# A change to a kernel

A Trainium2 kernel in Tile for eight cores. Each change is traced through the code before it is run; then its result is given, and at the end why.

## The inputs

From the reference program:

~~~python
D_MODEL = 2048
BATCH = 1
SEQ = 256
DEPTH = 1
GRID_W = 64
MEM_LEN = 256
ATT_HEAD_DIM = 128
ATT_WIDTH = D_MODEL // 2
ATT_HEADS = ATT_WIDTH // ATT_HEAD_DIM
ATT_KV_HEADS = 2
Q_BLOCK = 128
ROPE_THETA = 10000.0
ML_WIDTH = D_MODEL - ATT_WIDTH
ML_HEADS = 4
ML_V_DIM = ML_WIDTH // ML_HEADS
ML_QK_DIM = ML_V_DIM // 2
ML_CHUNK = 64
MIX_WIDTH = ATT_WIDTH + ML_WIDTH
IN_SPLITS = (ATT_WIDTH, ATT_KV_HEADS * ATT_HEAD_DIM, ATT_KV_HEADS * ATT_HEAD_DIM,
             ML_HEADS * ML_QK_DIM, ML_HEADS * ML_QK_DIM, ML_WIDTH, ML_WIDTH,
             2 * ML_HEADS, 2 * ML_HEADS)
IN_TOTAL = sum(IN_SPLITS)
XA_HEADS = 4
XA_HEAD_DIM = D_MODEL // XA_HEADS
PEER_HEADS = 8
PEER_NKEYS = 128
PEER_EXPERTS = PEER_NKEYS * PEER_NKEYS
PEER_TOPK = 16
PEER_QDIM = 256
PEER_BLOCK = 128
ALPHA = (2.0 * DEPTH) ** 0.25
BETA = (8.0 * DEPTH) ** -0.25
LN_EPS = 1e-5
RMS_EPS = 1e-6
kernel_name = "hybrid_attn_mlstm_peer_encoder"
_first_inputs = setup_float32
~~~

## The kernel

This version passes the check below. Parts that the changes do not touch are left out, as marked.

~~~python
import numpy as np
import concourse.bass as bass
from concourse import mybir
ACT = mybir.ActivationFunctionType
ALU = mybir.AluOpType
AX = mybir.AxisListType
BF = mybir.dt.bfloat16
F32 = mybir.dt.float32
U32 = mybir.dt.uint32
ALPHA = float(2.0 ** 0.25)
RG = [list(range(8))]
_dump = None
# ... lines 13 to 56 left out
def kernel(tc, ins, outs):
    nc = tc.nc
    V, S, G, T, D = nc.vector, nc.scalar, nc.gpsimd, nc.tensor, nc.sync
    out = outs[0]
    def dump(name, ap):
        if _dump is not None:
            _dump(nc, name, ap)
# ... lines 64 to 71 stand in the diff
            t = psm.tile([128, 512], F32, tag="mm", name="mm")
            return t
        def trp():
            return pst.tile([128, 4, 128], BF, tag="tr", name="tr")
        cur = [32768]
        def et(name, shape, dt=F32):
            n = 1
            for d_ in shape[1:]:
                n *= d_
            n = (n * (2 if dt == BF else 4) + 31) // 32 * 32
            t = big.tile(shape, dt, name=name, offset=cur[0])
            cur[0] += n
            assert cur[0] <= 65536
            return t
        class Ring:
            def __init__(self, name, shape, dt, n):
                self.ts = [et("%s%d" % (name, i), shape, dt) for i in range(n)]
# ... lines 89 to 92 left out
        E0 = 65536
        W0 = E0 + 49152
        S0, S1, S2, S3, S4, S5, S7 = 131584, 139776, 147968, 156160, 164352, 172544, 180800
# ... lines 96 to 100 left out
        cse = et("cse", [128, cnp.shape[1] - nlate])
        def C(k, lo=0, hi=None):
            o, w = co[k]
            hi = w if hi is None else hi
# ... lines 105 to 118 stand in the diff
        gb = sm.tile([128, 16], BF, name="gb")
        A_.dma_start(out=gb[:, 0:8], in_=ins["b_igate"][0].rearrange("a b -> (a b)").unsqueeze(0).to_broadcast([128, 8]))
        A_.dma_start(out=gb[:, 8:16], in_=ins["b_fgate"][0].rearrange("a b -> (a b)").unsqueeze(0).to_broadcast([128, 8]))
        A_.dma_start(out=cse[:], in_=cdram[:, nlate:])
        qkn = sm.tile([128, 2, 128], BF, name="qkn")
        A_.dma_start(out=qkn[:, 0, :], in_=ins["att_q_norm"][0:1, :].to_broadcast([128, 128]))
        A_.dma_start(out=qkn[:, 1, :], in_=ins["att_k_norm"][0:1, :].to_broadcast([128, 128]))
        prow = sm.tile([72, 128], BF, name="prow")
        for n, k in enumerate(["ln1_g", "ln1_b", "ln2_g", "ln2_b"]):
            A_.dma_start(out=prow[16 * n:16 * n + 16, :], in_=ins[k][0, :].rearrange("(c p) -> c p", p=128))
        A_.dma_start(out=prow[64:72, :], in_=ins["ml_norm"][0, :].rearrange("(c p) -> c p", p=128))
        wslice(w_att[:, :, 0:128], pid * 128, 128)
        wslice(w_att[:, :, 128:256], 1024 + (pid // 4) * 128, 128)
# ... lines 132 to 168 stand in the diff
        V.tensor_copy(out=iotab[:], in_=C("iota"))
        selb = sm.tile([128, 64], BF, name="selb")
        V.tensor_copy(out=selb[:], in_=C("sel"))
        onesf = sm.tile([128, 128], F32, name="onesf")
        V.memset(onesf[:], 1.0)
        onesb = sm.tile([128, 128], BF, name="onesb")
        V.memset(onesb[:], 1.0)
        eps5 = sm.tile([128, 1], F32, name="eps5")
# ... lines 177 to 193 stand in the diff
        dgR = Ring("dg", [128, 2, 2, 128], F32, 1)
        daR = Ring("da", [128, 256], F32, 2)
        WtR = Ring("Wt", [128, 256], BF, 4)
        hmR = Ring("hm", [128, 256], F32, 2)
        jkR = Ring("jk", [128, 256], BF, 2)
        mlbR = Ring("mlb", [128, 128], BF, 2)
# ... lines 200 to 205 stand in the diff
        gi = et("gi", [128, 2, 2])
        pgt = mm()
        for j in range(2):
            for k in range(16):
                T.matmul(pgt[:, 16 * j:16 * j + 16], lhsT=xT[:, k, j * 128:(j + 1) * 128], rhs=w_g[:, k, :], start=(k == 0), stop=(k == 15))
        V.tensor_tensor(out=gall[:], in0=pgt[:, 0:32].rearrange("p (j g) -> p j g", j=2), in1=gb[:].unsqueeze(1).to_broadcast([128, 2, 16]), op=ALU.add)
        V.tensor_copy(out=gi[:], in_=gall[:, :, bass.ds(hd, 2, step=4)])
        V.tensor_copy(out=lsg[:], in_=gall[:, :, bass.ds(hd + 8, 2, step=4)])
        V.scalar_tensor_tensor(out=lse[:], in0=lsg[:], scalar=-1.0, in1=lsg[:], op0=ALU.mult, op1=ALU.max)
# ... lines 215 to 220 stand in the diff
        for (j, d, terms) in seqs:
            o = pf[:, 2 * j + d:2 * j + d + 1]
            for n, (w, jj) in enumerate(terms):
                T.matmul(o, lhsT=(C(w) if w else onesf[:]), rhs=lf(jj, d), start=(n == 0), stop=(n == len(terms) - 1))
        Fc = tile_tmp("Fc", [128, 2, 2])
        V.tensor_copy(out=Fc[:], in_=pf[:, 0:4].rearrange("p (a b) -> p a b", a=2))
        gg = tile_tmp("gg", [128, 2, 2])
        V.tensor_tensor(out=gg[:], in0=gi[:], in1=Fc[:], op=ALU.subtract)
        dg = dgR()
# ... lines 230 to 235 stand in the diff
        cm = tile_tmp("cm", [128, 2, 2])
        junk = tile_tmp("junk", [128, 256])
        for j in range(2):
            for d in range(2):
                if d == 0:
                    lo, hi, mk = (0, 128, C("mf", 128, 256)) if j == 0 else (0, 256, C("mf"))
                else:
                    lo, hi, mk = (0, 256, C("mb")) if j == 0 else (128, 256, C("mb", 0, 128))
                V.tensor_tensor_reduce(out=junk[:, 0:hi - lo], in0=grow[:, d * 256 + lo:d * 256 + hi], in1=mk,
                                       scale=1.0, scalar=0.0, op0=ALU.add, op1=ALU.max, accum_out=cm[:, j, d:d + 1])
        flo = tile_tmp("flo", [128, 2, 2])
        V.tensor_tensor(out=flo[:], in0=Fc[:], in1=cm[:], op=ALU.add)
        S.activation(out=flo[:], in_=flo[:], func=ACT.Exp, scale=-1.0)
        dg2 = dgR()
# ... lines 250 to 271 stand in the diff
            for a in range(2):
                V.scalar_tensor_tensor(out=qk[:, j, a, :], in0=pa[j][:, a * 128:(a + 1) * 128], scalar=ssq[:, 2 * j + a:2 * j + a + 1],
                                       in1=qkn[:, a, :], op0=ALU.mult, op1=ALU.mult)
        rot = et("rot", [128, 2, 2, 128], F32)
        qkb = et("qkb", [128, 2, 2, 128], BF)
        aT = [et("aqT", [128, 2, 128], BF), et("akT", [128, 2, 128], BF)]
        for j in range(2):
            cosj = C("cos", j * 128, (j + 1) * 128)
            sinj = C("sin", j * 128, (j + 1) * 128)
            qv = qk[:, j].rearrange("p a (h r f) -> p a h r f", h=2, r=2)
            rv = rot[:, j].rearrange("p a (h r f) -> p a h r f", h=2, r=2)
            sv = sinj.rearrange("p (h r f) -> p h r f", h=2, r=2)
            for r in range(2):
                V.tensor_tensor(out=rv[:, :, :, r, :], in0=qv[:, :, :, 1 - r, :],
# ... lines 286 to 301 stand in the diff
            V.reduce_max(out=nmax[:, j:j + 1], in_=ps[:, 0:256], axis=AX.X)
            V.tensor_scalar(out=nmax[:, j:j + 1], in0=nmax[:, j:j + 1], scalar1=-sc_att, scalar2=None, op0=ALU.mult)
            pr = prR()
            S.activation(out=pr[:], in_=ps[:, 0:256], func=ACT.Exp, scale=sc_att, bias=nmax[:, j:j + 1], accum_out=rsum[:, j:j + 1])
# ... lines 306 to 344 stand in the diff
        Wt = {}
        for d, sc, lo, hi, mk in [(0, 0, 0, 256, C("mb")), (0, 1, 128, 256, C("mb", 0, 128)),
                                  (1, 0, 0, 128, C("mf", 128, 256)), (1, 1, 0, 256, C("mf"))]:
            da = daR()
            V.tensor_tensor(out=da[:, lo:hi], in0=mk, in1=crow[:, d * 256 + lo:d * 256 + hi], op=ALU.subtract)
            S.activation(out=da[:, lo:hi], in_=da[:, lo:hi], func=ACT.Exp, bias=gg[:, sc, d:d + 1])
# ... lines 351 to 356 stand in the diff
            for d in range(2):
                p = mm()
                scs = [0, 1] if (d == 0) == (j == 1) else [j]
                for n, sc in enumerate(scs):
                    T.matmul(p[:, 0:257], lhsT=Wt[(d, sc)][:, j * 128:(j + 1) * 128], rhs=vaug[:, sc, 0:257],
# ... lines 362 to 366 left out
        msq = tile_tmp("msq", [128, 2])
        mlp = trp()
        for j in range(2):
            hm = hmR()
            V.tensor_scalar(out=hm[:], in0=pn[(j, 0)][:, 0:256], scalar1=rden[:, j, 0:1], scalar2=None, op0=ALU.mult)
            V.scalar_tensor_tensor(out=hm[:], in0=pn[(j, 1)][:, 0:256], scalar=rden[:, j, 1:2], in1=hm[:], op0=ALU.mult, op1=ALU.add)
            jk = jkR()
            S.activation(out=jk[:], in_=hm[:], func=ACT.Square, accum_out=msq[:, j:j + 1])
# ... lines 375 to 381 stand in the diff
        with tc.collective(replica_groups=RG, shared_outs=[cat[:]], sems=2) as cc:
            for a in range(2):
# ... lines 384 to 389 stand in the diff
            sq = sm.tile([128, 2, 256], BF, name="sq" + name, tag="r1", bufs=2)
            V.tensor_tensor(out=sq[:], in0=zs[:], in1=zs[:], op=ALU.mult)
            pz = mm()
            for a, src in enumerate((zs, sq)):
                for m in range(2):
                    T.matmul(pz[0:1, a * 256:(a + 1) * 256], lhsT=onesb[:, 0:1], rhs=src[:, m, :], start=(m == 0), stop=(m == 1))
            stp = sm.tile([1, 512], F32, name="stp" + name, tag="stp")
            V.tensor_copy(out=stp[:], in_=pz[0:1, :])
            with tc.collective(replica_groups=RG, shared_outs=[zT[:], st8[:]], sems=2) as cc:
                n0 = cc.remote_dma_broadcast_einops(zT[:], zs[:].rearrange("p a b -> p (a b)"), remote_sem=cc.sems[0], repeat="R p f -> S p R f")
                n1 = cc.remote_dma_broadcast_einops(st8[:], stp[:], remote_sem=cc.sems[1], repeat="R p f -> S (R p) f")
                cc.wait_inc(cc.sems[0], n0, acquire=[zT[:]])
                cc.wait_inc(cc.sems[1], n1, acquire=[st8[:]])
            return zT[:].rearrange("p r (m t) -> p (r m) t", m=2), st8
        def col_stats(st8, name):
            pc = mm()
# ... lines 406 to 412 left out
            V.tensor_tensor(out=cs[:, :, 3:4], in0=cs[:, :, 3:4], in1=cs[:, :, 0:1], op=ALU.add)
            S.activation(out=cs[:, :, 1:2], in_=cs[:, :, 3:4], func=ACT.Ln, scale=-1.0, bias=eps5[:])
            S.activation(out=cs[:, :, 1:2], in_=cs[:, :, 1:2], func=ACT.Exp, scale=-0.5)
            return cs
        def row_stats(st8, name, dt):
            pr_ = mm()
            T.matmul(pr_[:], lhsT=onesf[0:8, :], rhs=st8[:], start=True, stop=True)
            rs = bt("rs1", [128, 2, 256], S1 + 4096, F32) if name == "1" else sm.tile([128, 2, 256], dt, name="rs" + name)
# ... lines 421 to 424 left out
            V.scalar_tensor_tensor(out=vr[:], in0=pr_[:, 256:512], scalar=1.0 / 2048, in1=vr[:], op0=ALU.mult, op1=ALU.subtract)
            S.activation(out=vr[:], in_=vr[:], func=ACT.Ln, bias=eps5[:])
            S.activation(out=rs[:, 1, :], in_=vr[:], func=ACT.Exp, scale=-0.5)
# ... lines 428 to 466 stand in the diff
            T.matmul(p[:, 0:256], lhsT=onesb[:], rhs=PZ[:, k, 0:256], start=(k == 0), stop=(k == 15))
# ... lines 468 to 509 stand in the diff
        cs1 = col_stats(st81, "1")
        st = sm.tile([128, 4], F32, name="st1")
        V.tensor_copy(out=st[:], in_=cs1[:, bass.ds(half, 1), :].rearrange("p a b -> p (a b)"))
        sx = sm.tile([128, 256], F32, name="sx", tag="mfr")
        V.scalar_tensor_tensor(out=sx[:], in0=c12[:, 0, :], scalar=st[:, 2:3], in1=px[:, 0:256], op0=ALU.mult, op1=ALU.add)
        V.scalar_tensor_tensor(out=sx[:], in0=sx[:], scalar=st[:, 1:2], in1=c12[:, 1, :], op0=ALU.mult, op1=ALU.add)
        xm = sm.tile([128, 2], F32, name="xm")
        V.reduce_max(out=xm[:, 0:1], in_=sx[:], axis=AX.X)
        V.tensor_scalar(out=xm[:, 0:1], in0=xm[:, 0:1], scalar1=-1.0, scalar2=None, op0=ALU.mult)
        S.activation(out=sx[:], in_=sx[:], func=ACT.Exp, bias=xm[:, 0:1], accum_out=xm[:, 1:2])
# ... lines 520 to 525 stand in the diff
        pxs = sm.tile([128, 256], BF, name="pxs")
        V.tensor_copy(out=pxs[:], in_=tp[:, 0:2, :].rearrange("p a b -> p (a b)"))
        pxT = bt("pxT", [128, 8, 256], E0 + 28672)
        with tc.collective(replica_groups=RG, shared_outs=[pxT[:]], sems=1) as cc:
            (r,) = cc.sems
            n = cc.remote_dma_broadcast_einops(pxT[:], pxs[:], remote_sem=r, repeat="R p f -> S p R f")
            cc.wait_inc(r, n, acquire=[pxT[:]])
        rs1 = row_stats(st81, "1", F32)
        ax1 = bt("ax1", [128, 2, 256], S1 + 2048, F32)
        V.tensor_tensor(out=ax1[:], in0=z1s[:], in1=rs1[:, 0, :].unsqueeze(1).to_broadcast([128, 2, 256]), op=ALU.subtract)
        V.tensor_tensor(out=ax1[:], in0=ax1[:], in1=rs1[:, 1, :].unsqueeze(1).to_broadcast([128, 2, 256]), op=ALU.mult)
        for m in range(2):
            V.tensor_scalar(out=ax1[:, m, :], in0=ax1[:, m, :], scalar1=g1o[:, m:m + 1], scalar2=g1o[:, 2 + m:3 + m], op0=ALU.mult, op1=ALU.add)
        z2s = bt("z2s", [128, 2, 256], 0)
        p = mm()
        for m in range(2):
            for h in range(4):
                for mc in range(2):
                    T.matmul(p[:, m * 256:(m + 1) * 256], lhsT=Vp[:, 2 * h + mc, m * 128:(m + 1) * 128],
                             rhs=pxT[:, 2 * h:2 * h + 2, mc * 128:(mc + 1) * 128], start=(h == 0 and mc == 0), stop=(h == 3 and mc == 1))
            V.tensor_tensor(out=z2s[:, m, :], in0=ax1[:, m, :], in1=p[:, m * 256:(m + 1) * 256], op=ALU.add)
        dump("z2s", z2s[:])
        z2v, st82 = send_z(z2s, S2, "2")
# ... lines 549 to 556 stand in the diff
            for k in range(16):
                T.matmul(p[:, 0:256], lhsT=z2v[:, k, j * 128:(j + 1) * 128], rhs=Wp[:, k, :], start=(k == 0), stop=(k == 15))
            pss.append(p)
        rs2 = row_stats(st82, "2", BF)
        cs2 = col_stats(st82, "2")
        x2T = bt("x2T", [128, 16, 256], S3)
        for k4 in range(4):
            xv = x2T[:, 4 * k4:4 * k4 + 4, :]
            V.tensor_tensor(out=xv, in0=z2v[:, 4 * k4:4 * k4 + 4, :], in1=rs2[:, 0, :].unsqueeze(1).to_broadcast([128, 4, 256]), op=ALU.subtract)
            V.tensor_tensor(out=xv, in0=xv, in1=rs2[:, 1, :].unsqueeze(1).to_broadcast([128, 4, 256]), op=ALU.mult)
            for k in range(4 * k4, 4 * k4 + 4):
                S.activation(out=x2T[:, k, :], in_=x2T[:, k, :], func=ACT.Identity, scale=lnT[:, 32 + k:33 + k], bias=lnT[:, 48 + k:49 + k])
        x2o = sm.tile([128, 16, 32], BF, name="x2o")
        V.tensor_scalar(out=x2o[:], in0=x2T[:, :, bass.ds(pid * 32, 32)], scalar1=ALPHA, scalar2=None, op0=ALU.mult)
        iotaE = bt("iotaE", [128, 128, 32], E0 + 16384)
        G.tensor_copy(out=iotaE[:], in_=iotab[:].unsqueeze(2).to_broadcast([128, 128, 32]))
        pack = sm.tile([128, 2, 48], BF, name="pack")
        for j in range(2):
            gcur = [E0 + j * 8192 // 2]
            def gt(name, shape, dt=F32):
                n = 4
                for d_ in shape[1:]:
# ... lines 579 to 609 left out
            S.activation(out=gx[:, 0:16], in_=bs[:], func=ACT.Exp, bias=gx[:, 16:17], accum_out=gx[:, 17:18])
# ... lines 611 to 620 left out
            for c in range(2):
                eq = bt("eq%d%d" % (j, c), [128, 16, 16], E0 + 8192 + 2048 + 1024 * (2 * j + c), F32)
                X = V
                X.tensor_tensor(out=eq[:], in0=abf[:, c, :].unsqueeze(2).to_broadcast([128, 16, 16]),
                                in1=C("iota", 0, 16).unsqueeze(1).to_broadcast([128, 16, 16]), op=ALU.is_equal)
                X.tensor_tensor(out=eq[:], in0=eq[:], in1=tif[:, c, :].unsqueeze(1).to_broadcast([128, 16, 16]), op=ALU.mult)
# ... lines 627 to 632 stand in the diff
        pks = sm.tile([48, 256], BF, name="pks")
        V.tensor_copy(out=pks[:], in_=tp[0:48, 0:2, :].rearrange("p a b -> p (a b)"))
        ijg = sm.tile([128, 3, 32], BF, name="ijg")
        with tc.collective(replica_groups=RG, shared_outs=[ijg[:]], sems=1) as cc:
            (r,) = cc.sems
            n = 0
# ... lines 639 to 644 stand in the diff
        bc = lambda y, lo, hi: ijg[:, y, :].unsqueeze(1).to_broadcast([128, hi - lo, 32])
        V.tensor_tensor(out=OI[:], in0=iotaE[:], in1=bc(0, 0, 128), op=ALU.is_equal)
        V.tensor_tensor(out=OI[:], in0=OI[:], in1=bc(2, 0, 128), op=ALU.mult)
        V.tensor_tensor(out=OJ[:], in0=iotaE[:], in1=bc(1, 0, 128), op=ALU.is_equal)
        for t4 in range(8):
            pg = mm()
# ... lines 651 to 654 left out
            S.activation(out=gv, in_=pg[:].rearrange("p (t i) -> p t i", t=4), func=ACT.Copy)
        Gr = bt("Gr", [128, 8, 512], E0 + 8192)
        with tc.collective(replica_groups=RG, shared_outs=[Gr[:]], sems=1) as cc:
            (r,) = cc.sems
# ... lines 659 to 675 stand in the diff
            A_.dma_start(out=l3[32 * q:32 * q + 32, 1, :], in_=ins["ln3_b"][0:1, q * 512:(q + 1) * 512].to_broadcast([32, 512]))
        for i in range(16):
            V.tensor_tensor(out=aTt[:, i].rearrange("p b s q -> p s b q"), in0=Hg[:, i, :].rearrange("p (s b q) -> p s b q", s=8, b=2),
                            in1=Gr[:, :, i * 32:(i + 1) * 32].rearrange("p s (b q) -> p s b q", b=2), op=ALU.mult)
        dump("aTt", aTt[:].rearrange("p i b s q -> p i (b s q)"))
        pfin = mm()
        rcv = []
        for db in range(4):
            part = bt("part%d" % db, [128, 2, 512], S3 + 2048 * db, BF)
            for b in range(2):
                p = mm()
                for i in range(16):
                    T.matmul(p[:], lhsT=aTt[:, i, b].rearrange("p s q -> p (s q)"), rhs=vsl[(db, i)], start=(i == 0), stop=(i == 15))
                if b == 0:
                    S.activation(out=part[:, b, :], in_=p[:], func=ACT.Copy)
                else:
                    V.tensor_copy(out=part[:, b, :], in_=p[:])
            rc = bt("rc%d" % db, [128, 2, 512], S2 + 2048 * db)
            with tc.collective(replica_groups=RG, shared_outs=[rc[:]], sems=1) as cc:
                (r,) = cc.sems
                n = cc.remote_dma_broadcast_einops(rc[:], part[:], remote_sem=r, rearrange="R (S q) b c -> S (R q) b c")
                cc.wait_inc(r, n, acquire=[rc[:]])
            rcv.append(rc)
        for db in range(4):
# ... lines 700 to 707 left out
        V.bn_stats(out=bn[:], in_=pfin[:])
        mv = sm.tile([128, 4], F32, name="mv")
        V.bn_aggr(out=mv[:, 0:2], in_=bn[:])
        V.tensor_tensor(out=mv[:, 2:3], in0=mv[:, 0:1], in1=mv[:, 0:1], op=ALU.mult)
        V.tensor_tensor(out=mv[:, 1:2], in0=mv[:, 1:2], in1=mv[:, 2:3], op=ALU.add)
# ... lines 713 to 715 left out
        V.tensor_copy(out=f3[:, 0:2], in_=pz[:, 0:2])
        V.tensor_tensor(out=f3[:, 2:3], in0=f3[:, 0:1], in1=f3[:, 0:1], op=ALU.mult)
        V.tensor_tensor(out=f3[:, 1:2], in0=f3[:, 1:2], in1=f3[:, 2:3], op=ALU.subtract)
        S.activation(out=f3[:, 1:2], in_=f3[:, 1:2], func=ACT.Ln, bias=eps5[:])
        S.activation(out=f3[:, 1:2], in_=f3[:, 1:2], func=ACT.Exp, scale=-0.5)
        fo = bt("fo", [128, 512], S4, F32)
        V.tensor_scalar(out=fo[:], in0=pfin[:], scalar1=f3[:, 0:1], scalar2=f3[:, 1:2], op0=ALU.subtract, op1=ALU.mult)
        V.tensor_tensor(out=fo[:], in0=fo[:], in1=l3[:, 0, :], op=ALU.mult)
        fob = bt("fob", [128, 512], S4 + 2048, BF)
        V.tensor_tensor(out=fob[:], in0=fo[:], in1=l3[:, 1, :], op=ALU.add)
        fr = bt("fr", [128, 2, 8, 256], 0)
        with tc.collective(replica_groups=RG, shared_outs=[fr[:]], sems=2) as cc:
            for a in range(2):
                n = cc.remote_dma_broadcast_einops(fr[:, a], fob[:, a * 256:(a + 1) * 256], remote_sem=cc.sems[a], repeat="R p f -> S p R f")
            for a in range(2):
                cc.wait_inc(cc.sems[a], n, acquire=[fr[:, a]])
# ... lines 732 to 734 left out
~~~

## The check

Each version is built for the chip and then run in the instruction-level simulator with its race detector on. The run must end, and the outputs must be finite and agree with the reference within bounds. A version can fail by a data race, a semaphore race, a deadlock, NaN or inf, wrong values, a read of memory that it has not written, or a refusal by the build. The simulator fills memory that was never written with NaN and refuses most reads of bytes that still belong to an earlier tile. Tile gives a tile its slot at its first write; tiles of one tag take their slots in the order in which the code first writes them, while other ready work may be reordered; a deadlock over slots is found when the kernel is built. The race detector takes semaphore waits and drains, with what follows from them, as order. Queue order serves between TensorE's matmuls and transposes, except in the row-tile case below; on another engine it does not order a compute instruction's write after an earlier compute instruction's read, whatever the distance. It also counts as data races, when nothing orders them, two engines on one PSUM bank and 32-partition quadrant, reads included; two matmuls from different row tiles of one tiling mode into one bank and quadrant; and two Pool instructions in which different Q7 cores both read or both write the same 16 partitions, the cores being counted from each operand's start partition. A wait on an engine's compute instruction covers its earlier compute instructions. Most reads of SBUF or PSUM bytes last written under another tensor's name are refused, padding included.

## Change 1, to the kernel above

~~~diff
--- before.py
+++ after.py
@@ -64,8 +64,15 @@
     pid = nc.partition_id(engines=[mybir.EngineType.SP, mybir.EngineType.DVE, mybir.EngineType.PE])
     with tc.sbuf_pool(name="big", bufs=1) as big, tc.sbuf_pool(name="small", bufs=1) as sm, \
             tc.psum_pool(name="mm", bufs=6) as psm, tc.psum_pool(name="tr", bufs=2) as pst, \
-            tc.manual_schedule(engines={mybir.EngineType.SP}):
+            tc.manual_schedule(engines={mybir.EngineType.SP, mybir.EngineType.PE}):
         S.preload_act_table_set("natural_log_exp_and_others")
+        hist = []
+        def ld(out, in_, tr=False, window=3):
+            ins_ = (D.dma_start_transpose if tr else D.dma_start)(out=out, in_=in_)
+            if len(hist) >= window:
+                tc.add_manual_dep(ins_.ins, hist[-window].ins.name,
+                                  mybir.DependencyInfo(mybir.DependencyClass.Sync, mybir.DependencyReason.DATA), reason="load window")
+            hist.append(ins_)
         def bt(name, shape, off, dt=BF):
             return big.tile(shape, dt, name=name, offset=off)
         def mm(n=512, p=128):
@@ -105,14 +112,14 @@
             return cst[:, o + lo:o + hi] if o < nlate else cse[:, o - nlate + lo:o - nlate + hi]
         A_ = nc.scalar
         xT = bt("xT", [128, 16, 256], S0)
-        D.dma_start_transpose(out=xT[:], in_=ins["x"][0, :, :])
+        ld(xT[:], ins["x"][0, :, :], tr=True)
         w_ml = bt("w_ml", [128, 16, 384], E0)
         w_qk = bt("w_qk", [128, 16, 256], E0 + 12288)
         w_att = bt("w_att", [128, 16, 384], E0 + 20480)
         w_g = sm.tile([128, 16, 16], BF, name="w_g")
         win = ins["w_in"]
         def wslice(dst, off, n):
-            D.dma_start(out=dst, in_=win[0, :, bass.ds(off, n)].rearrange("(c p) d -> p c d", p=128))
+            ld(dst, win[0, :, bass.ds(off, n)].rearrange("(c p) d -> p c d", p=128))
         hd = pid // 2
         A_.dma_start(out=w_g[:], in_=win[0, :, 4608:4624].rearrange("(c p) d -> p c d", p=128))
         A_.dma_start(out=cst[:], in_=cdram[:, 0:nlate])
@@ -132,37 +139,20 @@
         wslice(w_att[:, :, 256:384], 1280 + (pid // 4) * 128, 128)
         wslice(w_qk[:, :, 0:128], 1536 + hd * 128, 128)
         wslice(w_qk[:, :, 128:256], 2048 + hd * 128, 128)
-        wslice(w_ml[:, :, 0:128], 2560 + pid * 128, 128)
-        wslice(w_ml[:, :, 128:256], 2560 + (hd * 2 + 1 - pid % 2) * 128, 128)
+        wslice(w_ml[:, :, 0:256], 2560 + hd * 256, 256)
         wslice(w_ml[:, :, 256:384], 3584 + pid * 128, 128)
         w_out = bt("w_out", [128, 16, 256], S2)
-        D.dma_start(out=w_out[:], in_=ins["w_out"][0].rearrange("(c p) d -> p c d", p=128))
+        ld(w_out[:], ins["w_out"][0].rearrange("(c p) d -> p c d", p=128))
         memT = bt("memT", [128, 16, 256], S1)
-        D.dma_start_transpose(out=memT[:], in_=ins["mem"][0, :, :])
-        wk = bt("wk", [128, 16, 512], E0 + 32768)
+        ld(memT[:], ins["mem"][0, :, :], tr=True)
+        wk = [bt("wk%d" % q, [128, 4, 512], E0 + 32768 + 4096 * q) for q in range(4)]
         wkv = ins["xa_wk"][0].rearrange("(c p) d -> p c d", p=128)
+        for q in range(4):
+            ld(wk[q][:], wkv[:, 4 * q:4 * q + 4, :])
+        wv = bt("wv", [128, 16, 256], S3)
+        wvv = ins["xa_wv"][0].rearrange("(c p) d -> p c d", p=128)
         for q in range(2):
-            D.dma_start(out=wk[:, 8 * q:8 * q + 8, :], in_=wkv[:, 8 * q:8 * q + 8, :])
-        wqT = bt("wqT", [128, 4, 2048], W0)
-        for q in range(2):
-            D.dma_start_transpose(out=wqT[:, :, q * 1024:(q + 1) * 1024], in_=ins["xa_wq"][0, q * 1024:(q + 1) * 1024, :])
-        wv = bt("wv", [128, 16, 256], S3)
-        D.dma_start(out=wv[:], in_=ins["xa_wv"][0].rearrange("(c p) d -> p c d", p=128))
-        wo = bt("wo", [128, 16, 256], S4)
-        D.dma_start(out=wo[:], in_=ins["xa_wo"][0].rearrange("(c p) d -> p c d", p=128))
-        pwq = bt("pwq", [128, 16, 256], S5)
-        D.dma_start(out=pwq[:], in_=ins["peer_wq"][0].rearrange("(c p) d -> p c d", p=128))
-        subk = sm.tile([128, 2, 128], BF, name="subk")
-        D.dma_start(out=subk[:], in_=ins["peer_subkeys"][0, 0].rearrange("c k q -> k c q"))
-        vsl = {}
-        VB = [W0, E0 + 32768, E0 + 16384, E0]
-        def load_v(db):
-            for q in range(4):
-                t = bt("v%d_%d" % (db, q), [128, 4, 512], VB[db] + 4096 * q)
-                D.dma_start(out=t[:], in_=ins["peer_v"][0, q * 512:(q + 1) * 512, db * 512:(db + 1) * 512].rearrange("(i p) d -> p i d", p=128))
-                for a in range(4):
-                    vsl[(db, 4 * q + a)] = t[:, a, :]
-        load_v(0)
+            ld(wv[:, 8 * q:8 * q + 8, :], wvv[:, 8 * q:8 * q + 8, :])
         identb = sm.tile([128, 128], BF, name="identb")
         V.tensor_copy(out=identb[:], in_=C("ident"))
         iotab = sm.tile([128, 128], BF, name="iotab")
@@ -177,17 +167,6 @@
         V.memset(eps5[:], 1e-5)
         eps6 = sm.tile([128, 1], F32, name="eps6")
         V.memset(eps6[:], 1e-6)
-        lnp = trp()
-        T.transpose(lnp[:].rearrange("p a b -> p (a b)")[:, 0:72], prow[:], identb[0:72, 0:72])
-        lnT = sm.tile([128, 72], F32, name="lnT")
-        V.tensor_copy(out=lnT[:], in_=lnp[:].rearrange("p a b -> p (a b)")[:, 0:72])
-        lnTb = sm.tile([128, 72], BF, name="lnTb")
-        V.tensor_copy(out=lnTb[:], in_=lnT[:])
-        g1o = sm.tile([128, 4], F32, name="g1o")
-        V.tensor_scalar(out=g1o[:, 0:2], in0=lnT[:, bass.ds(pid * 2, 2)], scalar1=ALPHA, scalar2=None, op0=ALU.mult)
-        V.tensor_scalar(out=g1o[:, 2:4], in0=lnT[:, bass.ds(pid * 2 + 16, 2)], scalar1=ALPHA, scalar2=None, op0=ALU.mult)
-        mlno = sm.tile([128, 1], F32, name="mlno")
-        V.tensor_copy(out=mlno[:], in_=lnT[:, bass.ds(pid + 64, 1)])
         xo = sm.tile([128, 2, 256], BF, name="xo")
         V.tensor_copy(out=xo[:], in_=xT[:, bass.ds(pid * 2, 2), :])
         tile_tmp = et
@@ -200,6 +179,7 @@
         prR = Ring("pr", [128, 256], F32, 2)
         pbR = Ring("pb", [128, 256], BF, 2)
         x1s = sm.tile([128, 2, 256], BF, name="x1s")
+        half = pid % 2
         gall = et("gall", [128, 2, 16])
         lsg = et("lsg", [128, 2, 2])
         lse = et("lse", [128, 2, 2])
@@ -215,6 +195,20 @@
         S.activation(out=lse[:], in_=lse[:], func=ACT.Exp, scale=-1.0)
         S.activation(out=lse[:], in_=lse[:], func=ACT.Ln, bias=1.0)
         V.scalar_tensor_tensor(out=lsg[:], in0=lsg[:], scalar=0.0, in1=lse[:], op0=ALU.min, op1=ALU.subtract)
+        qk = et("qk", [128, 2, 2, 128], F32)
+        ssq = tile_tmp("ssq", [128, 4])
+        vat = et("vat", [128, 2, 128], BF)
+        pa = [mm(), mm()]
+        def att_proj(a):
+            for j in range(2):
+                for k in range(16):
+                    T.matmul(pa[j][:, a * 128:(a + 1) * 128], lhsT=xT[:, k, j * 128:(j + 1) * 128], rhs=w_att[:, k, a * 128:(a + 1) * 128], start=(k == 0), stop=(k == 15))
+                if a < 2:
+                    jk = jkR()
+                    S.activation(out=jk[:, 0:128], in_=pa[j][:, a * 128:(a + 1) * 128], func=ACT.Square, accum_out=ssq[:, 2 * j + a:2 * j + a + 1])
+                else:
+                    S.activation(out=vat[:, j, :], in_=pa[j][:, 256:384], func=ACT.Copy)
+        att_proj(0)
         pf = mm()
         lf = lambda j, d: lsg[:, j, d:d + 1]
         seqs = [(0, 0, [("ge", 0)]), (1, 0, [("ge", 1), (None, 0)]), (1, 1, [("le", 1)]), (0, 1, [("le", 0), (None, 1)])]
@@ -230,6 +224,7 @@
         for d in range(2):
             for j in range(2):
                 V.tensor_scalar(out=dg[:, d, j, :], in0=C("ident"), scalar1=gg[:, j, d:d + 1], scalar2=None, op0=ALU.mult)
+        att_proj(1)
         grow = mm()
         for d in range(2):
             T.matmul(grow[:, d * 256:(d + 1) * 256], lhsT=onesf[:], rhs=dg[:, d].rearrange("p a b -> p (a b)"), start=True, stop=True)
@@ -250,22 +245,10 @@
         for d in range(2):
             for j in range(2):
                 V.tensor_scalar(out=dg2[:, d, j, :], in0=C("ident"), scalar1=cm[:, j, d:d + 1], scalar2=None, op0=ALU.mult)
+        att_proj(2)
         crow = mm()
         for d in range(2):
             T.matmul(crow[:, d * 256:(d + 1) * 256], lhsT=onesf[:], rhs=dg2[:, d].rearrange("p a b -> p (a b)"), start=True, stop=True)
-        qk = et("qk", [128, 2, 2, 128], F32)
-        ssq = tile_tmp("ssq", [128, 4])
-        vat = et("vat", [128, 2, 128], BF)
-        pa = []
-        for j in range(2):
-            p = mm()
-            for k in range(16):
-                T.matmul(p[:, 0:384], lhsT=xT[:, k, j * 128:(j + 1) * 128], rhs=w_att[:, k, :], start=(k == 0), stop=(k == 15))
-            for a in range(2):
-                jk = jkR()
-                S.activation(out=jk[:, 0:128], in_=p[:, a * 128:(a + 1) * 128], func=ACT.Square, accum_out=ssq[:, 2 * j + a:2 * j + a + 1])
-            S.activation(out=vat[:, j, :], in_=p[:, 256:384], func=ACT.Copy)
-            pa.append(p)
         S.activation(out=ssq[:], in_=ssq[:], func=ACT.Ln, scale=1.0 / 128, bias=eps6[:])
         S.activation(out=ssq[:], in_=ssq[:], func=ACT.Exp, scale=-0.5)
         for j in range(2):
@@ -286,16 +269,37 @@
                                 in1=sv[:, :, r, :].unsqueeze(1).to_broadcast([128, 2, 2, 32]), op=ALU.mult)
             V.tensor_tensor(out=qk[:, j], in0=qk[:, j], in1=cosj.unsqueeze(1).to_broadcast([128, 2, 128]), op=ALU.mult)
             V.tensor_tensor(out=qkb[:, j], in0=qk[:, j], in1=rot[:, j], op=ALU.add)
+        lnp = trp()
+        T.transpose(lnp[:].rearrange("p a b -> p (a b)")[:, 0:72], prow[:], identb[0:72, 0:72])
+        lnT = sm.tile([128, 72], F32, name="lnT")
+        V.tensor_copy(out=lnT[:], in_=lnp[:].rearrange("p a b -> p (a b)")[:, 0:72])
+        lnTb = sm.tile([128, 72], BF, name="lnTb")
+        V.tensor_copy(out=lnTb[:], in_=lnT[:])
+        g1o = sm.tile([128, 4], F32, name="g1o")
+        V.tensor_scalar(out=g1o[:, 0:2], in0=lnT[:, bass.ds(pid * 2, 2)], scalar1=ALPHA, scalar2=None, op0=ALU.mult)
+        V.tensor_scalar(out=g1o[:, 2:4], in0=lnT[:, bass.ds(pid * 2 + 16, 2)], scalar1=ALPHA, scalar2=None, op0=ALU.mult)
+        mlno = sm.tile([128, 1], F32, name="mlno")
+        V.tensor_copy(out=mlno[:], in_=lnT[:, bass.ds(pid + 64, 1)])
+        qTs = et("qTs", [128, 256], BF)
+        kTs = et("kTs", [128, 256], BF)
+        pq = mm()
+        for k in range(16):
+            T.matmul(pq[:, 0:256], lhsT=w_qk[:, k, 0:128], rhs=xT[:, k, :], start=(k == 0), stop=(k == 15))
+        S.activation(out=qTs[:], in_=pq[:, 0:256], func=ACT.Copy)
         for a in range(2):
             tp = trp()
             for j in range(2):
                 T.transpose(tp[:, j, :], qkb[:, j, a, :], identb[:])
             V.tensor_copy(out=aT[a][:], in_=tp[:, 0:2, :])
+        pk = mm()
+        for k in range(16):
+            T.matmul(pk[:, 0:256], lhsT=w_qk[:, k, 128:256], rhs=xT[:, k, :], start=(k == 0), stop=(k == 15))
+        S.activation(out=kTs[:], in_=pk[:, 0:256], func=ACT.Copy, scale=float(128 ** -0.5))
         sc_att = float(128 ** -0.5)
         nmax = tile_tmp("nmax", [128, 2])
         rsum = tile_tmp("rsum", [128, 2])
         pT = et("pT", [128, 2, 2, 128], BF)
-        tpp = trp()
+        pbs = []
         for j in range(2):
             ps = mm()
             T.matmul(ps[:, 0:256], lhsT=aT[0][:, j, :], rhs=aT[1][:].rearrange("p a b -> p (a b)"), start=True, stop=True)
@@ -306,39 +310,7 @@
             V.reciprocal(out=rsum[:, j:j + 1], in_=rsum[:, j:j + 1])
             pb = pbR()
             V.tensor_scalar(out=pb[:], in0=pr[:], scalar1=rsum[:, j:j + 1], scalar2=None, op0=ALU.mult)
-            for kc in range(2):
-                T.transpose(tpp[:, kc * 2 + j, :], pb[:, kc * 128:(kc + 1) * 128], identb[:])
-        V.tensor_copy(out=pT[:].rearrange("p a b c -> p (a b) c"), in_=tpp[:])
-        po = mm()
-        for kc in range(2):
-            T.matmul(po[:, 0:256], lhsT=vat[:, kc, :], rhs=pT[:, kc].rearrange("p a b -> p (a b)"), start=(kc == 0), stop=(kc == 1))
-        V.tensor_copy(out=x1s[:, 0, :], in_=po[:, 0:256])
-        dump("x1s", x1s[:])
-        qTs = et("qTs", [128, 256], BF)
-        kTs = et("kTs", [128, 256], BF)
-        pq = mm()
-        for k in range(16):
-            T.matmul(pq[:, 0:256], lhsT=w_qk[:, k, 0:128], rhs=xT[:, k, :], start=(k == 0), stop=(k == 15))
-        S.activation(out=qTs[:], in_=pq[:, 0:256], func=ACT.Copy)
-        pk = mm()
-        for k in range(16):
-            T.matmul(pk[:, 0:256], lhsT=w_qk[:, k, 128:256], rhs=xT[:, k, :], start=(k == 0), stop=(k == 15))
-        S.activation(out=kTs[:], in_=pk[:, 0:256], func=ACT.Copy, scale=float(128 ** -0.5))
-        vaug = et("vaug", [128, 2, 258], BF)
-        V.memset(vaug[:, :, 256:258], 1.0)
-        lsm = et("lsm", [128, 2, 128])
-        for j in range(2):
-            pm = mm()
-            for k in range(16):
-                T.matmul(pm[:, 0:384], lhsT=xT[:, k, j * 128:(j + 1) * 128], rhs=w_ml[:, k, :], start=(k == 0), stop=(k == 15))
-            V.tensor_copy(out=lsm[:, j, :], in_=pm[:, 256:384])
-            S.activation(out=vaug[:, j, 0:256], in_=pm[:, 0:256], func=ACT.Copy)
-        sig = et("sig", [128, 2, 128])
-        V.scalar_tensor_tensor(out=sig[:], in0=lsm[:], scalar=-1.0, in1=lsm[:], op0=ALU.mult, op1=ALU.max)
-        S.activation(out=sig[:], in_=sig[:], func=ACT.Exp, scale=-1.0)
-        S.activation(out=sig[:], in_=sig[:], func=ACT.Ln, bias=1.0)
-        V.scalar_tensor_tensor(out=lsm[:], in0=lsm[:], scalar=0.0, in1=sig[:], op0=ALU.min, op1=ALU.subtract)
-        S.activation(out=sig[:], in_=lsm[:], func=ACT.Exp)
+            pbs.append(pb)
         pS = mm()
         for sc in range(2):
             T.matmul(pS[:, sc * 256:(sc + 1) * 256], lhsT=kTs[:, sc * 128:(sc + 1) * 128], rhs=qTs[:], start=True, stop=True)
@@ -351,6 +323,35 @@
             w = WtR()
             V.tensor_tensor(out=w[:, lo:hi], in0=da[:, lo:hi], in1=pS[:, sc * 256 + lo:sc * 256 + hi], op=ALU.mult)
             Wt[(d, sc)] = w
+        vaug = et("vaug", [128, 2, 258], BF)
+        V.memset(vaug[:, :, 256:258], 1.0)
+        for j in range(2):
+            pm = mm()
+            for k in range(16):
+                T.matmul(pm[:, 0:256], lhsT=xT[:, k, j * 128:(j + 1) * 128], rhs=w_ml[:, k, 0:256], start=(k == 0), stop=(k == 15))
+            S.activation(out=vaug[:, j, 0:256], in_=pm[:, 0:256], func=ACT.Copy)
+        tpp = trp()
+        for j in range(2):
+            for kc in range(2):
+                T.transpose(tpp[:, kc * 2 + j, :], pbs[j][:, kc * 128:(kc + 1) * 128], identb[:])
+        V.tensor_copy(out=pT[:].rearrange("p a b c -> p (a b) c"), in_=tpp[:])
+        sig = et("sig", [128, 2, 128])
+        lsm = et("lsm", [128, 2, 128])
+        pmo = mm()
+        for j in range(2):
+            for k in range(16):
+                T.matmul(pmo[:, j * 128:(j + 1) * 128], lhsT=xT[:, k, j * 128:(j + 1) * 128], rhs=w_ml[:, k, 256:384], start=(k == 0), stop=(k == 15))
+        V.tensor_copy(out=lsm[:].rearrange("p a b -> p (a b)"), in_=pmo[:, 0:256])
+        V.scalar_tensor_tensor(out=sig[:], in0=lsm[:], scalar=-1.0, in1=lsm[:], op0=ALU.mult, op1=ALU.max)
+        S.activation(out=sig[:], in_=sig[:], func=ACT.Exp, scale=-1.0)
+        S.activation(out=sig[:], in_=sig[:], func=ACT.Ln, bias=1.0)
+        V.scalar_tensor_tensor(out=lsm[:], in0=lsm[:], scalar=0.0, in1=sig[:], op0=ALU.min, op1=ALU.subtract)
+        S.activation(out=sig[:], in_=lsm[:], func=ACT.Exp)
+        po = mm()
+        for kc in range(2):
+            T.matmul(po[:, 0:256], lhsT=vat[:, kc, :], rhs=pT[:, kc].rearrange("p a b -> p (a b)"), start=(kc == 0), stop=(kc == 1))
+        V.tensor_copy(out=x1s[:, 0, :], in_=po[:, 0:256])
+        dump("x1s", x1s[:])
         rden = tile_tmp("rden", [128, 2, 2])
         pn = {}
         for j in range(2):
@@ -375,7 +376,7 @@
             S.activation(out=msq[:, j:j + 1], in_=msq[:, j:j + 1], func=ACT.Ln, scale=1.0 / 256, bias=eps6[:])
             S.activation(out=msq[:, j:j + 1], in_=msq[:, j:j + 1], func=ACT.Exp, scale=-0.5)
             mlb = mlbR()
-            V.scalar_tensor_tensor(out=mlb[:], in0=hm[:, 0:128], scalar=msq[:, j:j + 1], in1=sig[:, j, :], op0=ALU.mult, op1=ALU.mult)
+            V.scalar_tensor_tensor(out=mlb[:], in0=hm[:, bass.ds(half * 128, 128)], scalar=msq[:, j:j + 1], in1=sig[:, j, :], op0=ALU.mult, op1=ALU.mult)
             T.transpose(mlp[:, j, :], mlb[:], identb[:])
         V.tensor_scalar(out=x1s[:, 1, :], in0=mlp[:, 0:2, :].rearrange("p a b -> p (a b)"), scalar1=mlno[:], scalar2=None, op0=ALU.mult)
         cat = bt("cat", [128, 2, 8, 256], S7)
@@ -384,6 +385,34 @@
                 n = cc.remote_dma_broadcast_einops(cat[:, a], x1s[:, a, :], remote_sem=cc.sems[a], repeat="R p f -> S p R f")
             for a in range(2):
                 cc.wait_inc(cc.sems[a], n, acquire=[cat[:, a]])
+        wqT = []
+        def load_wq(lo, hi):
+          for q in range(lo, hi):
+            t = bt("wqT%d" % q, [128, 4, 512], W0 + 4096 * q)
+            ld(t[:], ins["xa_wq"][0, q * 512:(q + 1) * 512, :], tr=True)
+            wqT.append(t)
+        load_wq(0, 2)
+        kT = bt("kT", [128, 4, 256], E0 + 28672)
+        pkt = [mm() for _ in range(4)]
+        def kt_part(lo, hi):
+            for k in range(lo, hi):
+                for m in range(4):
+                    T.matmul(pkt[m][:, 0:256], lhsT=wk[k // 4][:, k % 4, m * 128:(m + 1) * 128], rhs=memT[:, k, :], start=(k == 0), stop=(k == 15))
+        kt_part(0, 16)
+        for m in range(4):
+            S.activation(out=kT[:, m, :], in_=pkt[m][:, 0:256], func=ACT.Copy, scale=float(512 ** -0.5))
+        vTs = bt("vTs", [128, 2, 256], S3 + 0) if False else sm.tile([128, 2, 256], BF, name="vTs")
+        pv = mm()
+        for m in range(2):
+            for k in range(16):
+                T.matmul(pv[:, m * 256:(m + 1) * 256], lhsT=wv[:, k, m * 128:(m + 1) * 128], rhs=memT[:, k, :], start=(k == 0), stop=(k == 15))
+        S.activation(out=vTs[:].rearrange("p a b -> p (a b)"), in_=pv[:], func=ACT.Copy)
+        vTa = bt("vTa", [128, 8, 512], E0)
+        with tc.collective(replica_groups=RG, shared_outs=[vTa[:]], sems=1) as cc:
+            (r,) = cc.sems
+            n = cc.remote_dma_broadcast_einops(vTa[:], vTs[:].rearrange("p a b -> p (a b)"), remote_sem=r, repeat="R p f -> S p R f")
+            cc.wait_inc(r, n, acquire=[vTa[:]])
+        load_wq(2, 4)
         def send_z(zs, off, name):
             zT = bt("zT" + name, [128, 8, 512], off)
             st8 = sm.tile([8, 512], F32, name="st8" + name, tag="st8")
@@ -428,39 +457,41 @@
             V.tensor_copy(out=rs[:, 0, :], in_=mf_[:])
             return rs
         z1s = sm.tile([128, 2, 256], BF, name="z1s", tag="r1", bufs=2)
-        p = mm()
+        py = [mm(), mm()]
+        for k in range(16):
+            for m in range(2):
+                T.matmul(py[m][:, 0:256], lhsT=w_out[:, k, m * 128:(m + 1) * 128], rhs=cat[:, k // 8, k % 8, :], start=(k == 0), stop=(k == 15))
         for m in range(2):
-            for k in range(16):
-                T.matmul(p[:, m * 256:(m + 1) * 256], lhsT=w_out[:, k, m * 128:(m + 1) * 128],
-                         rhs=cat[:, k // 8, k % 8, :], start=(k == 0), stop=(k == 15))
-            V.scalar_tensor_tensor(out=z1s[:, m, :], in0=xo[:, m, :], scalar=ALPHA, in1=p[:, m * 256:(m + 1) * 256], op0=ALU.mult, op1=ALU.add)
+            V.scalar_tensor_tensor(out=z1s[:, m, :], in0=xo[:, m, :], scalar=ALPHA, in1=py[m][:, 0:256], op0=ALU.mult, op1=ALU.add)
         dump("z1s", z1s[:])
         z1v, st81 = send_z(z1s, S0, "1")
-        vTs = sm.tile([128, 2, 256], BF, name="vTs", tag="r1", bufs=2)
-        pv = mm()
-        for m in range(2):
-            for k in range(16):
-                T.matmul(pv[:, m * 256:(m + 1) * 256], lhsT=wv[:, k, m * 128:(m + 1) * 128], rhs=memT[:, k, :], start=(k == 0), stop=(k == 15))
-        S.activation(out=vTs[:].rearrange("p a b -> p (a b)"), in_=pv[:], func=ACT.Copy)
-        vTa = bt("vTa", [128, 8, 512], E0)
-        with tc.collective(replica_groups=RG, shared_outs=[vTa[:]], sems=1) as cc:
-            (r,) = cc.sems
-            n = cc.remote_dma_broadcast_einops(vTa[:], vTs[:].rearrange("p a b -> p (a b)"), remote_sem=r, repeat="R p f -> S p R f")
-            cc.wait_inc(r, n, acquire=[vTa[:]])
-        kT = bt("kT", [128, 4, 256], E0 + 28672)
-        for m in range(4):
-            p = mm()
-            for k in range(16):
-                T.matmul(p[:, 0:256], lhsT=wk[:, k, m * 128:(m + 1) * 128], rhs=memT[:, k, :], start=(k == 0), stop=(k == 15))
-            S.activation(out=kT[:, m, :], in_=p[:, 0:256], func=ACT.Copy, scale=float(512 ** -0.5))
+        wo = bt("wo", [128, 16, 256], S4)
+        wov = ins["xa_wo"][0].rearrange("(c p) d -> p c d", p=128)
+        for q in range(2):
+            ld(wo[:, 8 * q:8 * q + 8, :], wov[:, 8 * q:8 * q + 8, :])
+        pwq = bt("pwq", [128, 16, 256], S5)
+        pwqv = ins["peer_wq"][0].rearrange("(c p) d -> p c d", p=128)
+        for q in range(2):
+            ld(pwq[:, 8 * q:8 * q + 8, :], pwqv[:, 8 * q:8 * q + 8, :])
+        subk = sm.tile([128, 2, 128], BF, name="subk")
+        ld(subk[:], ins["peer_subkeys"][0, 0].rearrange("c k q -> k c q"))
+        vsl = {}
+        VB = [W0, E0 + 32768, E0 + 16384, E0]
+        def load_v(db):
+            for q in range(4):
+                t = bt("v%d_%d" % (db, q), [128, 4, 512], VB[db] + 4096 * q)
+                ld(t[:], ins["peer_v"][0, q * 512:(q + 1) * 512, db * 512:(db + 1) * 512].rearrange("(i p) d -> p i d", p=128))
+                for a in range(4):
+                    vsl[(db, 4 * q + a)] = t[:, a, :]
+        load_v(0)
         PZ = bt("PZ", [128, 16, 256], E0 + 32768)
         Pr = bt("Pr", [128, 16, 256], E0 + 16384)
         for k in range(16):
             p = mm()
             for m in range(4):
-                T.matmul(p[:, 0:256], lhsT=wqT[:, m, k * 128:(k + 1) * 128], rhs=kT[:, m, :], start=(m == 0), stop=(m == 3))
+                T.matmul(p[:, 0:256], lhsT=wqT[k // 4][:, m, (k % 4) * 128:(k % 4 + 1) * 128], rhs=kT[:, m, :], start=(m == 0), stop=(m == 3))
             S.activation(out=Pr[:, k, :], in_=p[:, 0:256], func=ACT.Copy)
-            V.tensor_scalar(out=PZ[:, k, 0:256], in0=p[:, 0:256], scalar1=lnT[:, k:k + 1], scalar2=None, op0=ALU.mult)
+            V.tensor_scalar(out=PZ[:, k, :], in0=p[:, 0:256], scalar1=lnT[:, k:k + 1], scalar2=None, op0=ALU.mult)
         c12 = bt("c12", [128, 2, 256], S1, F32)
         p = mm()
         for k in range(16):
@@ -468,42 +499,6 @@
         for k in range(16):
             T.matmul(p[:, 256:512], lhsT=lnTb[:, 16 + k:17 + k].to_broadcast([128, 128]), rhs=Pr[:, k, :], start=(k == 0), stop=(k == 15))
         V.tensor_copy(out=c12[:].rearrange("p a b -> p (a b)"), in_=p[:])
-        subT = sm.tile([128, 2, 128], BF, name="subT")
-        tp = trp()
-        for c in range(2):
-            T.transpose(tp[:, c, :], subk[:, c, :], identb[:])
-        V.tensor_copy(out=subT[:], in_=tp[:, 0:2, :])
-        pwT = bt("pwT", [128, 2, 16, 128], E0 + 8192)
-        for c in range(2):
-            for k4 in range(4):
-                tp = trp()
-                for kk in range(4):
-                    T.transpose(tp[:, kk, :], pwq[:, k4 * 4 + kk, c * 128:(c + 1) * 128], identb[:])
-                V.tensor_copy(out=pwT[:, c, k4 * 4:(k4 + 1) * 4, :], in_=tp[:])
-        Wp = bt("Wp", [128, 16, 256], S5)
-        Wr = bt("Wr", [128, 16, 256], E0 + 16384)
-        for k in range(16):
-            p = mm()
-            for c in range(2):
-                T.matmul(p[:, c * 128:(c + 1) * 128], lhsT=pwT[:, c, k, :], rhs=subT[:, c, :], start=True, stop=True)
-            S.activation(out=Wr[:, k, :], in_=p[:, 0:256], func=ACT.Copy)
-            V.tensor_scalar(out=Wp[:, k, :], in0=p[:, 0:256], scalar1=lnT[:, 32 + k:33 + k], scalar2=None, op0=ALU.mult)
-        d12 = sm.tile([128, 2, 256], F32, name="d12")
-        p = mm()
-        for k in range(16):
-            T.matmul(p[:, 0:256], lhsT=onesb[:], rhs=Wp[:, k, :], start=(k == 0), stop=(k == 15))
-        for k in range(16):
-            T.matmul(p[:, 256:512], lhsT=lnTb[:, 48 + k:49 + k].to_broadcast([128, 128]), rhs=Wr[:, k, :], start=(k == 0), stop=(k == 15))
-        V.tensor_copy(out=d12[:].rearrange("p a b -> p (a b)"), in_=p[:])
-        Vp = bt("Vp", [128, 8, 256], E0 + 24576)
-        for h in range(4):
-            for mc in range(2):
-                p = mm()
-                for q in range(4):
-                    T.matmul(p[:, 0:256], lhsT=vTa[:].rearrange("p r (m t) -> p (r m) t", m=2)[:, 4 * h + q, mc * 128:(mc + 1) * 128],
-                             rhs=wo[:, 4 * h + q, :], start=(q == 0), stop=(q == 3))
-                S.activation(out=Vp[:, 2 * h + mc, :], in_=p[:, 0:256], func=ACT.Copy)
-        half = pid % 2
         px = mm()
         for k in range(16):
             T.matmul(px[:, 0:256], lhsT=z1v[:, k, bass.ds(half * 128, 128)], rhs=PZ[:, k, :], start=(k == 0), stop=(k == 15))
@@ -520,6 +515,14 @@
         V.reciprocal(out=xm[:, 1:2], in_=xm[:, 1:2])
         sxb = sm.tile([128, 256], BF, name="sxb")
         V.tensor_scalar(out=sxb[:], in0=sx[:], scalar1=xm[:, 1:2], scalar2=None, op0=ALU.mult)
+        Vp = bt("Vp", [128, 8, 256], E0 + 24576)
+        for h in range(4):
+            for mc in range(2):
+                p = mm()
+                for q in range(4):
+                    T.matmul(p[:, 0:256], lhsT=vTa[:].rearrange("p r (m t) -> p (r m) t", m=2)[:, 4 * h + q, mc * 128:(mc + 1) * 128],
+                             rhs=wo[:, 4 * h + q, :], start=(q == 0), stop=(q == 3))
+                S.activation(out=Vp[:, 2 * h + mc, :], in_=p[:, 0:256], func=ACT.Copy)
         tp = trp()
         for mc in range(2):
             T.transpose(tp[:, mc, :], sxb[:, mc * 128:(mc + 1) * 128], identb[:])
@@ -549,8 +552,37 @@
         uT = []
         for i in range(16):
             t = bt("u%d" % i, [128, 16, 128], 4096 * i)
-            D.dma_start_transpose(out=t[:], in_=ins["peer_u"][0, i * 128:(i + 1) * 128, :])
+            ld(t[:], ins["peer_u"][0, i * 128:(i + 1) * 128, :], tr=True)
             uT.append(t)
+        for db in range(1, 4):
+            load_v(db)
+        subT = sm.tile([128, 2, 128], BF, name="subT")
+        tp = trp()
+        for c in range(2):
+            T.transpose(tp[:, c, :], subk[:, c, :], identb[:])
+        V.tensor_copy(out=subT[:], in_=tp[:, 0:2, :])
+        pwT = bt("pwT", [128, 2, 16, 128], E0 + 8192)
+        for c in range(2):
+            for k4 in range(4):
+                tp = trp()
+                for kk in range(4):
+                    T.transpose(tp[:, kk, :], pwq[:, k4 * 4 + kk, c * 128:(c + 1) * 128], identb[:])
+                V.tensor_copy(out=pwT[:, c, k4 * 4:(k4 + 1) * 4, :], in_=tp[:])
+        Wp = bt("Wp", [128, 16, 256], S5)
+        Wr = bt("Wr", [128, 16, 256], E0 + 16384)
+        for k in range(16):
+            p = mm()
+            for c in range(2):
+                T.matmul(p[:, c * 128:(c + 1) * 128], lhsT=pwT[:, c, k, :], rhs=subT[:, c, :], start=True, stop=True)
+            S.activation(out=Wr[:, k, :], in_=p[:, 0:256], func=ACT.Copy)
+            V.tensor_scalar(out=Wp[:, k, :], in0=p[:, 0:256], scalar1=lnT[:, 32 + k:33 + k], scalar2=None, op0=ALU.mult)
+        d12 = sm.tile([128, 2, 256], F32, name="d12")
+        p = mm()
+        for k in range(16):
+            T.matmul(p[:, 0:256], lhsT=onesb[:], rhs=Wp[:, k, :], start=(k == 0), stop=(k == 15))
+        for k in range(16):
+            T.matmul(p[:, 256:512], lhsT=lnTb[:, 48 + k:49 + k].to_broadcast([128, 128]), rhs=Wr[:, k, :], start=(k == 0), stop=(k == 15))
+        V.tensor_copy(out=d12[:].rearrange("p a b -> p (a b)"), in_=p[:])
         pss = []
         for j in range(2):
             p = mm()
@@ -627,6 +659,17 @@
                 V.reduce_sum(out=pkf[:, c, :], in_=eq[:], axis=AX.X)
             V.tensor_copy(out=pack[:, j, 0:32], in_=pkf[:].rearrange("p a b -> p (a b)"))
         dump("pack", pack[:])
+        Hg = bt("Hg", [128, 16, 256], S1)
+        aTt = bt("aTt", [128, 16, 2, 8, 16], S0)
+        def u_part(lo, hi):
+            for i2 in range(lo, hi):
+                p = mm()
+                for a in range(2):
+                    i = 2 * i2 + a
+                    for k in range(16):
+                        T.matmul(p[:, a * 256:(a + 1) * 256], lhsT=uT[i][:, k, :], rhs=x2T[:, k, :], start=(k == 0), stop=(k == 15))
+                S.activation(out=Hg[:, 2 * i2:2 * i2 + 2, :].rearrange("p a b -> p (a b)"), in_=p[:], func=ACT.Gelu)
+        u_part(0, 5)
         tp = trp()
         for j in range(2):
             T.transpose(tp[0:48, j, :], pack[:, j, :], identb[:])
@@ -639,6 +682,7 @@
             for y in range(3):
                 n += cc.remote_dma_broadcast_einops(ijg[:, y, :], pks[16 * y:16 * y + 16, :], remote_sem=r, rearrange="R p (S t) -> S (R p) t")
             cc.wait_inc(r, n, acquire=[ijg[:]])
+        u_part(5, 8)
         OJ = bt("OJ", [128, 128, 32], S4)
         OI = bt("OI", [128, 128, 32], S5)
         Gs = bt("Gs", [128, 128, 32], S7)
@@ -659,17 +703,6 @@
             n = cc.remote_dma_broadcast_einops(Gr[:], Gs[:].rearrange("p i t -> p (i t)"), remote_sem=r, rearrange="R p (S f) -> S p R f")
             cc.wait_inc(r, n, acquire=[Gr[:]])
         dump("Gr", Gr[:])
-        Hg = bt("Hg", [128, 16, 256], S1)
-        aTt = bt("aTt", [128, 16, 2, 8, 16], S0)
-        for i2 in range(8):
-            p = mm()
-            for a in range(2):
-                i = 2 * i2 + a
-                for k in range(16):
-                    T.matmul(p[:, a * 256:(a + 1) * 256], lhsT=uT[i][:, k, :], rhs=x2T[:, k, :], start=(k == 0), stop=(k == 15))
-            S.activation(out=Hg[:, 2 * i2:2 * i2 + 2, :].rearrange("p a b -> p (a b)"), in_=p[:], func=ACT.Gelu)
-        for db in range(1, 4):
-            load_v(db)
         l3 = bt("l3", [128, 2, 512], S5)
         for q in range(4):
             A_.dma_start(out=l3[32 * q:32 * q + 32, 0, :], in_=ins["ln3_g"][0:1, q * 512:(q + 1) * 512].to_broadcast([32, 512]))
~~~

### Trace

1. Hunks in order.
- PE joins SP in `manual_schedule`, and `ld` adds a three-deep load window on SP.
- `xT` and `wslice` go through `ld`.
- `w_ml` takes one 256-column slice at `hd * 256`. `wk` and `wqT` become four tiles each, and `wv` is loaded in halves. The loads of `wo`, `pwq`, `subk` and `load_v(0)` move down.
- The `lnT` group moves below the rotary part.
- `half` is defined early, and `att_proj` splits the attention projection over two `mm` tiles.
- `pq`, `pk`, the `pS`/`Wt` loop, `vaug`, `tpp`, `pmo` and `po` are reordered.
- `mlb` reads `hm` at `bass.ds(half * 128, 128)`.
- `kT`, `vTs` and `vTa` move before `send_z`. `vTs` loses tag `r1`.
- `py` uses two banks. `Vp` moves after `sxb`.
- `for db in range(1, 4): load_v(db)` moves up, right after the `uT` loads. `subT`, `pwT`, `Wp`, `Wr` and `d12` move below it.
- `Hg`/`u_part` is split around the `ijg` collective.

2. Window. For the first three loads `len(hist)` is 0, 1, 2, so there is no edge. The fourth waits on `hist[-3]`, the first, and the last waits three back. Every edge points backward on SP, so the window alone makes no cycle.

3. Mixed head columns. Does `w_ml[:, :, 0:256]` still give this core its own half? For pid 5, `hd` is 2 and the slice is 2560+512 to 2560+768. `half` is 1, so `hm[:, 128:256]` is columns 640 to 767 of the value block, which is `pid * 128` = 640. The mean square covers all 256 columns and ignores their order. For pid 0 the half is 0:128. The gate columns 256:384 stay at `3584 + pid * 128`. DVE is in the `partition_id` list. The values hold.

4. PSUM groups. `pa[j]` receives three groups at columns 0, 128 and 256, each with `start=(k == 0)`. The Trainium skill's PSUM page says a `first_mm` clears the bits of the whole bank but leaves the data. Group a=0 has finished all 16 steps before a=1 starts, so its data survives. `pkt` interleaves four open groups, but in four separate tiles, hence four banks. `py` interleaves two groups in two banks. In `pmo` the j groups run one after the other. No partial sum is lost.

5. Slots of `mm` (6) with PE in code order. Live at `crow`: `pa[0]`, `pa[1]`, `grow` until the reduces, `crow`; that is four. At `pq`, `pk`, `ps`, `ps`, `pS`, the `pa` pair has its readers earlier in code and `crow` stays until the `da` loop. The seventh tile always waits on a reader that needs no later PE work. `pkt` takes four, `pv` a fifth. `pss` holds two across `row_stats` and `col_stats`, each of which uses one. No cycle over `mm`. On `tr`, `lnp` and the first `tp` take free slots; the second `tp`, `tpp` and `mlp` each wait for a copy printed earlier.

6. First writes of moved names. `lnT` now precedes `mlno`, `PZ` and the `Wp` loop. `identb` is written before `lnp`. `kT` is complete before `Pr`. `subk` and `pwq` are loaded before `subT` and `pwT`. Tag `r1` now runs `z1s`, `sq1`, `sq2`; the last read of `z1s`, in `ax1`, is printed before the second `send_z`. All are written under their names first.

7. Small growth: `vTs` alone adds 1024 bytes to `small`. The total there cannot be formed because some allocations are left out.

8. Early fixed offsets. `vTa` at E0 takes 8192 bytes over `w_ml`, whose last reader, the `pmo` loop, is above it. `kT` at E0+28672 to 30720 lies in `w_att`, last read in `att_proj(2)`. `PZ` lies over `wk0` and `wk1`, last read in `kt_part`. `v0_q` at W0 + 4096q lies over `wqT`, whose reads come later in code, in the `Pr` loop. The load waits for the release of `wqT`, and those matmuls need nothing from `v0`. These are consistent.

9. The moved `load_v(1..3)`. `VB = [W0, E0 + 32768, E0 + 16384, E0]`, each tile 4*512*2 = 4096 bytes.
- `v1_0`..`v1_3` cover E0+32768 to 49152, over `PZ`, which was last read by `px` above.
- `v2_0`, `v2_1` cover E0+16384 to 24576.
- `v3_2`, `v3_3` cover E0+8192 to 16384.

Which tiles now follow in code? `pwT` at E0+8192 has 2*16*128*2 = 8192 bytes, exactly `v3_2` and `v3_3`. `Wr` at E0+16384 has 8192 bytes, exactly `v2_0` and `v2_1`. `iotaE` is on the same bytes as `Wr`. The `gt` tiles start at E0 and E0+4096, `eq` starts at E0+10240, and `Gr` is at E0+8192. Before the change all of these stood above the three loads.

10. Can the `v2` and `v3` tiles be freed in time? Their readers are the last matmuls, `rhs=vsl[(db, i)]`, with `lhsT=aTt[...]`. On PE, now in code order, those stand after the `d12` group, which reads `Wr` through `rhs=Wr[:, k, :]`. If `v2_0` holds its bytes first, `Wr` waits for the final matmuls, and they wait behind the `d12` matmuls, which wait for `Wr`. `pwT` against `v3_2` makes the same ring, and so does `Gr`: `aTt` needs `Gr`, and the readers of `v3_2` need `aTt`.

11. Could the loads simply come later in time? A slot is taken at the first write and ready work may be reordered, so `pwT` and `Wr` could take their bytes while SP is still held on the `u` loads: `u0` waits for `z2s`, and the window holds 16 transposes. `iotaE` could follow on the idle Pool queue, and `v2_0` would then wait for it. For `v3_2`, though, `Gr` must also come first, after the `ijg` collective. Once `iotaE` is released, SP runs on through `v2` and `v3`, and nothing printed holds `v3_2` back behind `Gr`. How the builder orders overlapping explicit offsets is not printed. By code order the ring is certain; by readiness it is possible.

12. `u_part(0, 5)` writes `Hg` at S1 over `c12`, `ax1` and `rs1`, all read earlier. `x2T` at S3 is whole by then, and `part` at S3 comes after `u_part(5, 8)`. This place is sound.

13. Weighing. Arithmetic, banks and moved names close. The one open fault is that `load_v(2)` and `load_v(3)` claim bytes that `pwT`, `Wr`, `iotaE` and `Gr` need before the readers of those `v` tiles can run. The forecast is a cycle over slots found at the build, with some chance that readiness order lets every scratch tile go first.

Verdict before the run: it deadlocks (chance of passing: 36 in 100).

### Result

The version deadlocked.

~~~text
concourse.bass_interp.DeadlockException: Deadlock detected!
Tile tr_1187 (needed by I-1188, InstMatmult from kernel.py::569) is waiting for a slot of tag 'tr' (without tag= or offset=, a tile's tag is its name) of pool 'tr' (bufs=2); all of that tag's slots are held by tr_1175, tr_1181.
Tile pwT_1174 (needed by I-1180, InstTensorCopy from kernel.py::570) is waiting for a slot of tag 'offset=73728 bytes=8192 bufs=1 align_bytes=32' of pool 'big' (bufs=1); live tiles on the bytes of that tag's free slots: v3_2_1165, v3_3_1167.
If the tiles on a line above must be live at the same time, raise bufs= for their tag or give some of them another tag.
If tiles on the same bytes must be live at the same time, give one of them other bytes, for example with offset= or a larger ring window.
Core 0, ins I-1189, InstMatmult from kernel.py::569 deadlocked waiting for instruction I-1188, InstMatmult from kernel.py::569 to start in instruction I-1189
Core 0, ins I-1190, InstMatmult from kernel.py::569 deadlocked waiting for instruction I-1189, InstMatmult from kernel.py::569 to start in instruction I-1190
Core 0, ins I-1192, InstTensorCopy from kernel.py::570 deadlocked waiting for instruction I-1188, InstMatmult from kernel.py::569 to complete in instruction I-1192
Core 0, ins I-1192, InstTensorCopy from kernel.py::570 deadlocked waiting for instruction I-1190, InstMatmult from kernel.py::569 to complete in instruction I-1192
Core 0, ins I-1192, InstTensorCopy from kernel.py::570 deadlocked waiting for instruction I-1191, InstMatmult 
~~~

## Trying a fix

Steps 9 and 10 found this fault. `pwT_1174` asks for 8192 bytes at 73728, which is `E0 + 8192`, held by `v3_2_1165` and `v3_3_1167`. The waiting `tr_1187` follows from it. The cut message names no `v2` tile, but the `Wr` ring of step 10 needs the same cure.

~~~diff
--- before.py
+++ after.py
@@ -555,6 +555,5 @@
             ld(t[:], ins["peer_u"][0, i * 128:(i + 1) * 128, :], tr=True)
             uT.append(t)
-        for db in range(1, 4):
-            load_v(db)
+        load_v(1)
         subT = sm.tile([128, 2, 128], BF, name="subT")
         tp = trp()
@@ -704,4 +703,6 @@
             cc.wait_inc(r, n, acquire=[Gr[:]])
         dump("Gr", Gr[:])
+        for db in range(2, 4):
+            load_v(db)
         l3 = bt("l3", [128, 2, 512], S5)
         for q in range(4):
~~~

`pwT`, `Wr`, `iotaE`, the `eq` tiles and `Gr` are now first written before `v2` and `v3`, and none of their readers needs those weights. `load_v(1)` stays early, over `PZ`, which is already read. No bytes are added and the window still points backward. The remaining risk is a fault the build never reached: `u_part(0, 5)` on the ordered PE queue needs `u8` and `u9`, which lie on `et` bytes that left-out lines might still read. Chance of passing: 84 in 100.

The patched version passed the check.

The run confirms the cure in the simulator (the patched version was not run on a chip): the rings at `v2` and `v3` are gone, and the feared fault at `u8` and `u9` did not show. It gives up the early prefetch of `v2` and `v3`. `load_v(2)` could also stand after the `OJ` line, the last printed reader of `iotaE`; no run tested that, nor a version in which only one of `load_v(2)` and `load_v(3)` is moved back.

## Why change 1 failed

Of tiles placed by offset that overlap, Tile keeps the first writes in program order, each waiting for the last use of the tiles written earlier on its bytes. A prefetched tile may therefore stand before a scratch tile on the same bytes only if none of its own uses needs anything from that scratch tile, neither as data, directly or through other work, nor through a manually ordered queue.

In the first kernel the three loads stood after `Gr`, behind `pwT`, `Wr`, `iotaE` and the `eq` tiles, so each scratch tile had its bytes before a weight tile claimed them. The full `tr` pool is only a consequence.

On a chip. The build stops while the instructions are being ordered, so no program exists and nothing reaches a chip.

The trace in hindsight. The forecast was right. Steps 9 and 10 decided it, and they hold: the byte ranges put the scratch tiles on the weight tiles, and the final readers stand behind that scratch work on PE. Step 9 names only `PZ` under `v1`; the upper half of those bytes held `wk2` and `wk3`, last read in `kt_part`, so the early place of `load_v(1)` is sound, and the patched version keeps it.

Step 11 left open whether readiness could let the scratch tiles take their bytes first. It could not: overlapping tiles placed by offset keep the program order of their first writes, whatever is ready.

The rings that step 10 gives for `Wr` and `Gr` are not named in the message, and neither was run alone. The arithmetic, bank and `mm` slot doubts closed in steps 3 to 8 and 12 sit in lines that the patched version keeps.

To carry over. When a prefetch into fixed offsets is moved earlier, list every later tile on the same bytes and check whether any use of the prefetched tile depends on it, through data or through the order of a manually scheduled engine.
